# A change to a kernel

A Trainium2 kernel in Tile. Each change is traced through the code before it is run; then its result is given, and at the end why.

## The inputs

From the reference program:

~~~python
D_MODEL = 1024
BATCH = 1
SEQ = 1024
DEPTH = 2
N_MIXERS = 2
N_S5_LAYERS = (DEPTH + 1) // 2
N_ATTN_LAYERS = DEPTH // 2
N_META = 16
GRID_W = 64
HEAD_DIM = 64
N_Q_HEADS = D_MODEL // HEAD_DIM
N_KV_HEADS = N_Q_HEADS // 4
Q_PER_KV = N_Q_HEADS // N_KV_HEADS
QKV_WIDTH = (N_Q_HEADS + 2 * N_KV_HEADS) * HEAD_DIM
QUERY_BLOCK = 128
ROPE_THETA = 10000.0
ROPE_AXIS_DIM = HEAD_DIM // 2
QK_EPS = 1e-6
S5_GROUP_CH = 16
S5_GROUPS = D_MODEL // S5_GROUP_CH
S5_STATE = 64
S5_DT_MIN = 1e-3
S5_DT_MAX = 1e-1
D_FF = -(-8 * D_MODEL // (3 * 256)) * 256
LN_EPS = 1e-5
DEEPNORM_ALPHA = (2.0 * DEPTH) ** 0.25
DEEPNORM_BETA = (8.0 * DEPTH) ** -0.25
kernel_name = "hybrid_s5_gqa_deepnorm_encoder"
~~~

The reference program's inputs, by name, type and shape:

~~~text
x: float32 [1, 1024, 1024]
meta_tokens: float32 [16, 1024]
s5_lambda_re: float32 [1, 2, 64, 64]
s5_lambda_im: float32 [1, 2, 64, 64]
s5_log_dt: float32 [1, 2, 64]
s5_b_re: float32 [1, 2, 64, 64, 16]
s5_b_im: float32 [1, 2, 64, 64, 16]
s5_c_re: float32 [1, 2, 64, 16, 64]
s5_c_im: float32 [1, 2, 64, 16, 64]
s5_d: float32 [1, 1024]
s5_w_glu: float32 [1, 1024, 1024]
s5_w_out: float32 [1, 1024, 1024]
attn_w_qkv: float32 [1, 1024, 1536]
attn_q_gain: float32 [1, 64]
attn_k_gain: float32 [1, 64]
attn_w_out: float32 [1, 1024, 1024]
ffn_w_gate: float32 [2, 1024, 2816]
ffn_w_up: float32 [2, 1024, 2816]
ffn_w_down: float32 [2, 2816, 1024]
ln_gain: float32 [2, 2, 1024]
ln_bias: float32 [2, 2, 1024]
~~~

## The kernel

This version passes the check below. Parts that the changes do not touch are left out, as marked.

~~~python
import math
from contextlib import ExitStack
import concourse.bass as bass
import concourse.tile as tile
from concourse import mybir
from concourse._compat import with_exitstack
from concourse.masks import make_identity
FP32 = mybir.dt.float32
FP32R = mybir.dt.float32r
INT32 = mybir.dt.int32
ACTF = mybir.ActivationFunctionType
ALU = mybir.AluOpType
PSUM = bass.MemoryType.PSUM
L = 1040
D = 1024
# ... lines 16 to 25 stand in the diff
def bc(ap, dim, n):
    a = ap.unsqueeze(dim)
    shape = list(a.shape)
    shape[dim] = n
    return a.to_broadcast(shape)
class Pools:
    def __init__(self, tc):
        self.tc = tc
        self.open = {}
    def __call__(self, name, bufs=1, **kw):
        cm = self.tc.tile_pool(name=name, bufs=bufs, **kw)
        p = cm.__enter__()
        self.open[name] = cm
        return p
    def close(self, *names):
        for n in names:
            self.open.pop(n).__exit__(None, None, None)
    def close_all(self):
        for n in list(self.open)[::-1]:
            self.close(n)
def exp_parts(nc, pool, x, shape, name):
    V = nc.vector
    magic = 1.5 * 2.0 ** 23
    n = pool.tile(shape, FP32, name=name + "n")
    f = pool.tile(shape, FP32, name=name + "f")
    q = pool.tile(shape, FP32, name=name + "q")
    i2 = pool.tile(shape, INT32, name=name + "i")
    e = pool.tile(shape, FP32, name=name + "e")
    em = pool.tile(shape, FP32, name=name + "m")
    p2 = i2.bitcast(FP32)
    ts, stt = V.tensor_scalar, V.scalar_tensor_tensor
    M, AD, SU = ALU.mult, ALU.add, ALU.subtract
    ops = [
        lambda: ts(out=x, in0=x, scalar1=-87.0, scalar2=88.0, op0=ALU.max, op1=ALU.min),
        lambda: ts(out=n, in0=x, scalar1=1.0 / math.log(2.0), scalar2=magic, op0=M, op1=AD),
        lambda: ts(out=n, in0=n, scalar1=magic, scalar2=None, op0=SU),
        lambda: stt(out=f, in0=n, scalar=-0.693359375, in1=x, op0=M, op1=AD),
        lambda: stt(out=f, in0=n, scalar=2.12194440054690583e-4, in1=f, op0=M, op1=AD),
        lambda: ts(out=i2, in0=n, scalar1=127.0, scalar2=2.0 ** 23, op0=AD, op1=M),
        lambda: ts(out=q, in0=f, scalar1=1.0 / 5040.0, scalar2=None, op0=M),
    ]
    for c in (720.0, 120.0, 24.0, 6.0, 2.0, 1.0):
        ops.append(lambda c=c: stt(out=q, in0=q, scalar=1.0 / c, in1=f, op0=AD, op1=M))
    ops += [
        lambda: stt(out=e, in0=q, scalar=1.0, in1=p2, op0=AD, op1=M),
        lambda: V.tensor_tensor(out=q, in0=q, in1=p2, op=M),
        lambda: stt(out=em, in0=p2, scalar=1.0, in1=q, op0=SU, op1=AD),
    ]
    return (e, em), ops
def split_const(x, bits, n):
    out = []
    for _ in range(n - 1):
        m, e = math.frexp(x)
        c = math.ldexp(math.floor(m * 2 ** bits), e - bits)
        out.append(c)
        x -= c
    out.append(x)
    return out
def cmul(nc, out_r, out_i, ar, ai, br, bi, t1, t2, eng=None):
    V = eng or nc.vector
    V.tensor_tensor(out=t1, in0=ar, in1=br, op=ALU.mult)
    V.tensor_tensor(out=t2, in0=ai, in1=bi, op=ALU.mult)
    V.tensor_tensor(out=out_r, in0=t1, in1=t2, op=ALU.subtract)
    V.tensor_tensor(out=t1, in0=ar, in1=bi, op=ALU.mult)
    V.tensor_tensor(out=t2, in0=ai, in1=br, op=ALU.mult)
# ... lines 91 to 103 stand in the diff
    U = Uv(acc)
    tab = P("s5_tab")
    tab2 = P("s5_tab2")
    gp = P("s5_g", bufs=2)
    pw_p = P("s5_pw")
    xin = P("s5_xin", bufs=2)
    p1 = P("s5_in")
    xg_p = P("s5_xg")
    pc = P("s5_pc")
    ldt = pc.tile([64, 2], FP32, name="ldt")
    lre3 = pc.tile([64, 2, 64], FP32, name="lre")
    lim3 = pc.tile([64, 2, 64], FP32, name="lim")
    nc.sync.dma_start(out=lre3, in_=a["s5_lambda_re"][0].rearrange("d g p -> g d p"))
    nc.sync.dma_start(out=lim3, in_=a["s5_lambda_im"][0].rearrange("d g p -> g d p"))
    with nc.allow_non_contiguous_dma(reason="small"):
        nc.scalar.dma_start(out=ldt, in_=a["s5_log_dt"][0].rearrange("d g -> g d"))
    dsr = p1.tile([64, CH], FP32, name="dsr")
    def load_param(x):
        r = p1.tile([128, 2048], FP32, tag="raw", name="raw_" + x)
        for i, part in enumerate(("re", "im")):
            h, src = r[64 * i:64 * i + 64], a[f"s5_{x}_{part}"][0]
            if x == "b":
                nc.sync.dma_start(out=h.rearrange("g (d x) -> g d x", d=2), in_=src.rearrange("d g p c -> g d (p c)"))
            else:
                for d in range(2):
                    nc.sync.dma_start(out=h.rearrange("g (c d p) -> g c d p", c=CH, d=2)[:, :, d, :], in_=src[d])
        return r
    XK = {}
    def load_x(q):
        XK[q] = xin.tile([128, T, 256], FP32, tag="XK", name="XK")
        cs = slice(256 * q, 256 * q + 256)
        nc.sync.dma_start(out=XK[q][2:], in_=a["x"][0, 0:1008, cs].rearrange("(k t) d -> k t d", t=T))
        nc.sync.dma_start(out=XK[q][0:2], in_=a["meta_tokens"][:, cs].rearrange("(k t) d -> k t d", t=T))
    XT = xg_p.tile([128, T, CH], FP32, name="XT")
    load_x(0)
    raw_b = load_param("b")
    load_x(1)
    for k in range(2):
        nc.sync.dma_start(out=XT[64 * k:64 * k + 64],
                          in_=a["x"][0, 1008 + T * k:1008 + T * k + T, :].rearrange("t (g c) -> g t c", c=CH))
    def xg_copy(p, n):
        XG = xg_p.tile([128, 4 * n, T, CH], FP32, tag=f"XG{n}", name="XG", bufs=1 if n > 1 else 2)
        src = XK[p // 4][:, :, 64 * (p % 4):64 * (p % 4) + 64 * n]
        A.copy(out=XG, in_=src.rearrange("k t (g c) -> k g t c", c=CH))
        return XG
    def x_main(p, XG):
        b = bank()
        for j in range(4):
            transpose(b[:, 128 * j:128 * j + 128], XG[:, j].rearrange("k t c -> k (t c)"))
        A.copy(out=U[:, 4 * p:4 * p + 4, 0:128], in_=b.rearrange("p (g k) -> p g k", g=4))
    def x_tail():
        b = bank()
        transpose(b[:, :128], XT.rearrange("p t c -> p (t c)"))
        A.copy(out=U[:, :, 128:130], in_=b[:, :128].rearrange("p (k g) -> p g k", k=2))
    def param_T(x, raw):
        PT = tab.tile([128, 2, G, CH], FP32, name=x + "T")
        for h in range(4):
            b = bank()
            for c4 in range(4):
                c = 4 * h + c4
                transpose(b[:, c4 * 128:c4 * 128 + 128], raw[:, c::CH] if x == "b" else raw[:, c * 128:c * 128 + 128])
            A.copy(out=PT[:, :, :, 4 * h:4 * h + 4], in_=b.rearrange("p (c i g) -> p i g c", c=4, g=G))
        return PT[:, 0], PT[:, 1]
    load_x(2)
    raw_c = load_param("c")
    nc.sync.dma_start(out=dsr, in_=a["s5_d"][0].rearrange("(g c) -> g c", c=CH))
    load_x(3)
    A.preload_act_table_set("silu_and_others")
    shp = [64, 128]
    magic = 1.5 * 2.0 ** 23
    t = {n: pc.tile(shp, FP32, name=n) for n in
         ("xr", "th", "kk", "sn", "sh", "cm", "nr", "t1", "t2", "rden")}
    lre = lre3.rearrange("g d p -> g (d p)")
    lim = lim3.rearrange("g d p -> g (d p)")
    dt_, ops = exp_parts(nc, pc, ldt, [64, 2], "dt")
    for o in ops:
        o()
    for src, dst in ((lre3, t["xr"]), (lim3, t["th"])):
        V.tensor_tensor(out=dst.rearrange("g (d p) -> g d p", d=2), in0=src, in1=bc(dt_[0], 2, 64), op=ALU.mult)
    (mag, em), ops = exp_parts(nc, pc, t["xr"], shp, "mg")
    th, kk = t["th"], t["kk"]
    red = [
        lambda: V.tensor_scalar(out=kk, in0=th, scalar1=1.0 / (2.0 * math.pi), scalar2=magic, op0=ALU.mult, op1=ALU.add),
        lambda: V.tensor_scalar(out=kk, in0=kk, scalar1=magic, scalar2=None, op0=ALU.subtract),
    ]
    for c in split_const(2.0 * math.pi, 9, 4):
        red.append(lambda c=c: V.scalar_tensor_tensor(out=th, in0=kk, scalar=-c, in1=th, op0=ALU.mult, op1=ALU.add))
    red.append(lambda: V.tensor_scalar(out=th, in0=th, scalar1=-3.1415925, scalar2=3.1415925, op0=ALU.max, op1=ALU.min))
    red.append(lambda: A.activation(out=t["sh"], in_=th, func=ACTF.Sin, scale=0.5))
    red.append(lambda: A.activation(out=t["sn"], in_=th, func=ACTF.Sin))
    red.append(lambda: V.tensor_tensor(out=t["t1"], in0=lre, in1=lre, op=ALU.mult))
    red.append(lambda: V.tensor_tensor(out=t["t2"], in0=lim, in1=lim, op=ALU.mult))
    red.append(lambda: V.tensor_tensor(out=t["t1"], in0=t["t1"], in1=t["t2"], op=ALU.add))
    red.append(lambda: V.reciprocal(out=t["rden"], in_=t["t1"]))
    XG0 = xg_copy(0, 4)
    for i in range(max(len(red), len(ops))):
        for lst in (red, ops):
            if i < len(lst):
                lst[i]()
    for p in range(4):
        x_main(p, XG0[:, 4 * p:4 * p + 4])
    AC = pc.tile([64, 4, 128], FP32, name="AC")
    cm, nr, sh, sn, t1, t2, rden = (t[n] for n in ("cm", "nr", "sh", "sn", "t1", "t2", "rden"))
    V.scalar_tensor_tensor(out=cm, in0=sh, scalar=-2.0, in1=sh, op0=ALU.mult, op1=ALU.mult)
    V.tensor_tensor(out=AC[:, 1], in0=mag, in1=sn, op=ALU.mult)
    V.scalar_tensor_tensor(out=nr, in0=cm, scalar=1.0, in1=em, op0=ALU.add, op1=ALU.mult)
    V.tensor_tensor(out=nr, in0=nr, in1=cm, op=ALU.add)
    V.tensor_scalar(out=AC[:, 0], in0=nr, scalar1=1.0, scalar2=None, op0=ALU.add)
    u1 = pc.tile(shp, FP32, name="u1")
    u2 = pc.tile(shp, FP32, name="u2")
    V.tensor_tensor(out=t1, in0=nr, in1=lre, op=ALU.mult)
    V.tensor_tensor(out=t2, in0=AC[:, 1], in1=lim, op=ALU.mult)
    V.tensor_tensor(out=u1, in0=AC[:, 1], in1=lre, op=ALU.mult)
    V.tensor_tensor(out=u2, in0=nr, in1=lim, op=ALU.mult)
    V.tensor_tensor(out=t1, in0=t1, in1=t2, op=ALU.add)
    V.tensor_tensor(out=u1, in0=u1, in1=u2, op=ALU.subtract)
    V.tensor_tensor(out=AC[:, 2], in0=t1, in1=rden, op=ALU.mult)
    V.tensor_tensor(out=AC[:, 3], in0=u1, in1=rden, op=ALU.mult)
    acT = pw_p.tile([128, 4, G], FP32, name="acT")
# ... lines 223 to 232 stand in the diff
    PO.memset(PW[:, 0, 0], 1.0)
# ... lines 234 to 239 stand in the diff
        x_main(4 + p, XG1[:, 4 * p:4 * p + 4])
    for n in (1, 2, 4):
        s1 = w1[:, :n * G].rearrange("p (n g) -> p n g", g=G)
        s2 = w2[:, :n * G].rearrange("p (n g) -> p n g", g=G)
# ... lines 244 to 250 stand in the diff
        parts = [(rs, src[rs, 0, sl], src[rs, 1, sl]) for rs, sl in ((fw, sf), (bw, sb))]
        for rs, re, im in parts:
            eng.tensor_tensor(out=dst[1][rs], in0=re, in1=im, op=ALU.add)
            eng.tensor_tensor(out=dst[2][rs], in0=im if sign > 0 else re, in1=re if sign > 0 else im, op=ALU.subtract)
        yield
        for rs, re, im in parts:
            A.copy(out=dst[0][rs], in_=re)
    for _ in tables(V, G3, PW, slice(8, 0, -1), slice(1, 9), 1):
        pass
    Cr, Ci = param_T("c", raw_c)
    dsk = tab.tile([CH, G], FP32, name="dsk")
    b = bank()
    transpose(b[:CH, :G], dsr)
    A.copy(out=dsk, in_=b[:CH, :G])
    Cs = tab.tile([128, G, CH], FP32, name="Cs")
    xs_p = P("s5_xs", side="right")
    XS = xs_p.tile([128, NK, 2, G], FP32, name="XS")
    PO.memset(XS[:, 0], 0.0)
    NB = 4
    def g_batch(gb):
        gs = slice(NB * gb, NB * gb + NB)
# ... lines 272 to 279 stand in the diff
        V.tensor_tensor(out=k2, in0=k1, in1=k2, op=ALU.subtract)
        V.tensor_tensor(out=k3, in0=k1, in1=k3, op=ALU.add)
        W = gp.tile([128, NB, 2, 128], FP32, tag="W", name="W")
        for c2, src in enumerate((k2, k3)):
            b = bank()
            for j in range(NB):
                transpose(b[:, j * 128:(j + 1) * 128], src[:, j].rearrange("p s c -> p (s c)"))
            A.copy(out=W[:, :, c2, :], in_=b.rearrange("p (g m) -> p g m", g=NB))
        return W
    def x_batch(gb, W):
        for j0 in range(0, NB, 2):
            b = psx.tile([128, 2, 512], FP32, tag="bx", name="bx")
            g = NB * gb + j0
            for j in range(2):
                for c2 in range(2):
                    PE.matmul(b[0:64, j, c2 * NK:c2 * NK + NK - 1], W[:, j0 + j, c2, 0:64], U[:, g + j, 0:NK - 1],
# ... lines 296 to 311 stand in the diff
    def E(c2, g):
        return Eh[2 * g // G][:, c2, g % (G // 2)]
    def e_batch(gb):
        gs = slice(NB * gb, NB * gb + NB)
        g0 = NB * gb % (G // 2)
        q_r, q_s, q_d = (bc(q[:, :, gs].rearrange("p s g -> p g s"), 3, CH) for q in E3)
        c_r, c_i, c_s = (bc(c[:, gs], 2, T) for c in (Cr, Ci, Cs))
        er, ei = (Eh[2 * gb // NG][:, i, g0:g0 + NB] for i in range(2))
        PO.tensor_tensor(out=ek, in0=c_s, in1=q_r, op=ALU.mult)
        PO.tensor_tensor(out=er, in0=c_i, in1=q_s, op=ALU.mult)
        PO.tensor_tensor(out=er, in0=ek, in1=er, op=ALU.subtract)
# ... lines 323 to 341 stand in the diff
        W = Wn
    for q in range(4):
# ... lines 344 to 353 stand in the diff
    A.mul(SB[:, 1, 1], PW[:, 1, 8], -1.0)
    P.close("s5_pw", "s5_g", "s5_tab2")
    Eh[1] = P("s5_e1", side="right").tile([128, 2, G // 2, T, CH], FP32, name="E1")
    rp = P("s5_r")
    TA = rp.tile([128, 2, G], FP32, name="TA")
    TS = rp.tile([128, 2, G], FP32, name="TS")
    def inside(gb):
        gs = slice(NB * gb, NB * gb + NB)
        dI = rp.tile([CH, NB, CH], FP32, tag="dI", name="dI")
        PO.tensor_tensor(out=dI, in0=bc(ident[:CH, :CH], 1, NB), in1=bc(dsk[:, gs], 2, CH), op=ALU.mult)
        yield 2
        b = bank()
        for j in range(NB):
            g = NB * gb + j
            for c2, src in enumerate((Br, Bi)):
                for d in range(2):
                    r = slice(64 * d, 64 * d + 64)
                    PE.matmul(b[32 * d:32 * d + CH, j * 128:(j + 1) * 128], src[r, g],
                              E(c2, g)[r].rearrange("p s c -> p (s c)"), start=(c2 == 0), stop=(c2 == 1))
        yield 6
        Z = rp.tile([CH, NB, 2 * T - 1, CH], FP32, tag="Z", name="Z", bufs=2)
        bv = b[:64].rearrange("p (g s c) -> p g s c", g=NB, s=T)
        f0 = rp.tile([CH, NB, CH], FP32, tag="f0", name="f0")
        A.copy(out=f0, in_=bv[0:16, :, 0, :])
        A.copy(out=Z[:, :, 0:T, :], in_=bv[32:48])
        A.copy(out=Z[:, :, T:, :], in_=bv[0:16, :, 1:T, :])
        PO.tensor_tensor(out=dI, in0=dI, in1=f0, op=ALU.add)
        PO.tensor_tensor(out=Z[:, :, T - 1, :], in0=Z[:, :, T - 1, :], in1=dI, op=ALU.add)
        yield 8
        M0 = rp.tile([128, NB, 128], FP32, tag="M0", name="M0", bufs=2)
        Zf = Z.rearrange("p g s c -> p g (s c)")
        for t in range(T):
            o = (T - 1 - t) * CH
            nc.sync.dma_start(out=M0[CH * t:CH * t + CH], in_=Zf[:, :, o:o + 128])
        yield Y_AT
        banks = []
        for j0 in range(0, NB, 2):
            b = bank()
            for j in range(2):
                PE.matmul(b[:, j * NK:(j + 1) * NK], M0[:, j0 + j], U[:, NB * gb + j0 + j, :], start=True, stop=True)
            banks.append(b)
        yield Y_AT + 3
        for j0, b in zip(range(0, NB, 2), banks):
            g = NB * gb + j0
# ... lines 398 to 404 stand in the diff
        for cs, cp in [(slice(0, 2), A.copy)] if lo else [(slice(0, 1), A.copy), (slice(1, 2), V.tensor_copy)]:
            cp(out=XS[64:, lo:hi, cs], in_=XS[64:, m1 - 1:m0 - 1 if m0 else None:-1, cs])
            cp(out=XS[64:, m0:m1, cs], in_=t[:, ::-1, cs])
    work = {}
    cuts = [65, 61, 57, 53, 49, 45, 41, 37, 33, 29, 25, 21, 17, 13, 10, 7, 4, 0]
    sw = [(lo, hi) for hi, lo in zip(cuts, cuts[1:])]
    begun = []
    IN = {}
    def inputs(i):
        n = min(4, NK - i)
        t = psc.tile([128, 4, 2, G], FP32, tag="in", name="IN", bufs=2)
        A.copy(out=t[:, :n], in_=XS[:, i:i + n])
        for k in range(n):
            IN[i + k] = t[:, k]
# ... lines 419 to 427 stand in the diff
            if i >= work[gb][1]:
                at = next(work[gb][0], None)
# ... lines 430 to 436 stand in the diff
        V.tensor_tensor(out=TA, in0=SB[:, 0], in1=st, op=ALU.mult)
# ... lines 438 to 447 stand in the diff
            pass
    P.close("s5_r", "s5_tab")
    split = late()
    y_p = P("s5_y", bufs=2)
    assert not sw and len(begun) == 1
    next(begun.pop()[1], None)
    ys = {}
    for ft in range(KT):
        for g0 in range(8 * ft, 8 * ft + 8, 2):
            b = bank()
            for j in range(2):
                g = g0 + j
                for c2 in range(2):
                    PE.matmul(b[:, j * NK:(j + 1) * NK], E(c2, g).rearrange("p s c -> p (s c)"), XS[:, :, c2, g],
                              start=(c2 == 0), stop=(c2 == 1))
            V.tensor_tensor(out=U[:, g0:g0 + 2, :], in0=U[:, g0:g0 + 2, :],
                            in1=b[:, :2 * NK].rearrange("p (g k) -> p g k", g=2), op=ALU.add)
        for _ in range({1: 2, 7: 1}.get(ft, 0)):
            split()
        if ft % 2:
            dst = ydram[(ft - 1) * 128:(ft + 1) * 128].rearrange("(g c) t k -> t c g k", c=CH)
            for t in range(T):
                eng = nc.gpsimd if t % 4 == 3 else nc.sync
                eng.dma_start(out=dst[t], in_=U[16 * t:16 * t + 16, 8 * ft - 8:8 * ft + 8, :])
            if ft < LATE_FT:
                for f in (ft - 1, ft):
# ... lines 474 to 480 stand in the diff
    return y
def gelu(nc, acc, y, ft):
    nc.scalar.activation(out=acc[:, ft, :].rearrange("p (k t) -> p t k", t=T), in_=y, func=ACTF.Gelu)
def Uv(acc):
    return acc.rearrange("p f (g k) -> p (f g) k", k=NK)
class Weights:
    def __init__(self, nc, n_units, n_raw):
        self.nc, self.nu, self.nr = nc, n_units, n_raw
        self.src = []
        self.centre = {}
        self.on_pool = set()
        self.raw = []
        self.unit = []
        self.free = []
        self.base = 0
        self.limit = 10 ** 6
    def add(self, src, shape):
        self.src.append((src, shape))
        self.free.append(False)
        return len(self.src) - 1
    def dma(self):
        while len(self.raw) < min(len(self.src), len(self.unit) + self.nr):
            src, shape = self.src[len(self.raw)]
            r = self.rp.tile([128, 1024], FP32, tag="raw", name="raw")
            if len(shape) == 2:
                r3 = r.rearrange("p (a b) -> p a b", a=shape[0])
                self.nc.sync.dma_start(out=r3, in_=src)
            else:
                self.nc.sync.dma_start(out=r, in_=src)
            self.raw.append(r)
    def split(self):
        n = len(self.unit)
        self.dma()
        r = self.raw[n]
        u = self.up[(n - self.base) % self.nu // (self.nu // 2)].tile([128, 2, 1024], FP32R, tag="unit", name="unit")
        A, V = self.nc.scalar, self.nc.vector
        c = self.centre.get(n, False)
        if c is None:
            m = self.rp.tile([128, 1], FP32, tag="mean", name="mean")
            A.activation(out=u[:, 1], in_=r, func=ACTF.Copy, scale=-1.0 / 1024, accum_out=m)
            c = m
        if c is False:
            A.copy(out=u[:, 0], in_=r)
            E = self.nc.gpsimd if n in self.on_pool else V
            E.tensor_tensor(out=u[:, 1], in0=r, in1=u[:, 0].bitcast(FP32), op=ALU.subtract)
        else:
            w = 1024 // c.shape[1]
            for i in range(c.shape[1]):
                x = slice(w * i, w * i + w)
                A.activation(out=u[:, 0, x], in_=r[:, x], func=ACTF.Identity, bias=c[:, i:i + 1])
                V.scalar_tensor_tensor(out=u[:, 1, x], in0=r[:, x], scalar=c[:, i:i + 1], in1=u[:, 0, x].bitcast(FP32),
                                       op0=ALU.add, op1=ALU.subtract)
        self.unit.append(u)
        self.dma()
    def tick(self):
        n = len(self.unit)
        if n < min(len(self.src), self.limit) and (n < self.nu or self.free[n - self.nu]):
            self.split()
    def get(self, n):
        while len(self.unit) <= n:
            assert len(self.unit) < self.nu or self.free[len(self.unit) - self.nu], (len(self.unit), n)
# ... lines 542 to 557 left out
class Net:
    def __init__(self, nc, tc, P, a):
        self.nc, self.tc, self.P, self.a = nc, tc, P, a
        self.bg = []
        self.ln_s = {}
    def group_done(self, work=HALF, tick=True):
        if tick:
            self.w.tick()
        for it in list(self.bg):
            it[1] -= work
            while it in self.bg and it[1] <= 0:
                self.bg_step(it)
    def bg_step(self, it):
        try:
            it[1] += next(it[0])
        except StopIteration:
            self.bg.remove(it)
    def start(self, gen, key):
        it = [gen, 0, key]
        self.bg.append(it)
        self.bg_step(it)
        return it
    def flush(self, key):
        for it in list(self.bg):
            while it[2] == key and it in self.bg:
                self.bg_step(it)
    def bank(self, name="bk"):
        return self.ps.tile([128, 512], FP32, tag="b", name=name)
# ... lines 586 to 594 left out
    def rstd(self, v, eps, n, pool):
        A, V = self.nc.scalar, self.nc.vector
        y = pool.tile([128, 348], FP32, tag="y", name="rs_y", bufs=2)[:, :n]
        u = pool.tile([128, 348], FP32, tag="u", name="rs_u", bufs=2)[:, :n]
        A.activation(out=y, in_=v, func=ACTF.Ln, bias=eps)
        A.activation(out=y, in_=y, func=ACTF.Exp, scale=-0.5)
        A.activation(out=u, in_=y, func=ACTF.Square)
        V.scalar_tensor_tensor(out=u, in0=v, scalar=eps, in1=u, op0=ALU.add, op1=ALU.mult)
        V.scalar_tensor_tensor(out=u, in0=u, scalar=3.0, in1=y, op0=ALU.subtract, op1=ALU.mult)
        return u
    def ln_square(self, t, o, on_dve=False):
# ... lines 606 to 612 left out
        if o > 1:
            (nc.vector if on_dve else nc.gpsimd).tensor_tensor(out=part, in0=part, in1=sq, op=ALU.add)
    def layer_norm(self, tok, ln, last=False, save=None):
        nc = self.nc
        V, A, PE, PO = nc.vector, nc.scalar, nc.tensor, nc.gpsimd
# ... lines 618 to 622 left out
        yield (3,3,3)[tok] if ln == 1 else 3.0
        v = self.bank()[:, :n]
# ... lines 625 to 630 left out
        def finish(k):
            if not last:
                V.scalar_tensor_tensor(out=self.Hl[:, k, t0:t0 + n], in0=x[k], scalar=bias(k),
                                       in1=self.Hh[:, k, t0:t0 + n].bitcast(FP32), op0=ALU.add, op1=ALU.subtract)
        for k in range(KT):
# ... lines 636 to 640 left out
            if k % 2:
                yield 1.8
        finish(KT - 2)
        finish(KT - 1)
        def residual():
            yield (20.,20.,20.)[tok] if ln == 1 else 28.0
            sz = tp.tile([128, 348], FP32, tag="s", name="lnz", bufs=2)[:, :n]
            for k in range(1, KT):
                PO.tensor_tensor(out=sz, in0=x[0] if k == 1 else sz, in1=x[k], op=ALU.add)
                yield 0.9
            yield 4.0
            mz = self.bank()[:, :n]
            PE.matmul(mz, self.ones, sz, start=True, stop=True)
            for k in range(KT):
                b = self.bias_c[:, 8 * ln + k:8 * ln + k + 1]
                V.scalar_tensor_tensor(out=x[k], in0=x[k], scalar=b, in1=mz, op0=ALU.add, op1=ALU.subtract)
                yield 0.9
# ... lines 658 to 662 left out
    def split(self, k, t0, n):
        x = self.acc[:, k, t0:t0 + n]
        h = self.Hh[:, k, t0:t0 + n]
        self.nc.scalar.copy(out=h, in_=x)
# ... lines 667 to 670 left out
    def terms(self, units, j, tok):
        t0, n = TOK[tok]
        out = []
        for k in range(KT):
            u = self.w.get(units[k // 4])
            c = (k % 4) * 256 + j * 128
            out.append((u[:, 0, c:c + 128], u[:, 1, c:c + 128], self.Hh[:, k, t0:t0 + n], self.Hl[:, k, t0:t0 + n]))
        return out
    def add_square(self, wt, c0):
        v = wt.rearrange("(k p) n -> p k n", p=128)
        return [self.w.add(v[:, 4 * h:4 * h + 4, c0:c0 + 256], (4, 256)) for h in range(2)]
    def linear(self, pairs, evac, after=None, tail=1, phases=None):
        np_ = len(pairs)
        seq = []
        if phases:
            banks = {}
            for n, (prepare, ks) in enumerate(phases):
                prepare(ks)
                for t in range(3):
                    for j in range(2):
                        if n == 0:
                            banks[j, t] = self.bank()[:, :TOK[t][1]]
# ... lines 693 to 704 left out
        for i, j, t, end in seq:
            b = self.bank()[:, :TOK[t][1]]
# ... lines 707 to 713 left out
    def ffn(self, i, units, ln, last=False, save=None):
        nc = self.nc
        V, A = nc.vector, nc.scalar
        n_ch = NF // 2
        def gate_up(c, gt, f, t):
            ug, uu, _ = units[c]
# ... lines 720 to 722 left out
            bg = self.bank()[:, :n]
            self.prod(bg, self.terms(ug, f, t))
            self.group_done()
            bu = self.bank()[:, :n]
# ... lines 727 to 731 left out
            A.copy(out=gh, in_=sg)
            V.tensor_tensor(out=gt[:, 1, f, t0:t0 + n], in0=sg, in1=gh.bitcast(FP32), op=ALU.subtract)
            self.group_done()
        def down(c, gt, t):
# ... lines 736 to 739 left out
            for o in range(KT):
                b = self.bank()[:, :n]
                tm = []
                for f in range(2):
                    u = self.w.get(ud[f])
                    tm.append((u[:, 0, o * 128:(o + 1) * 128], u[:, 1, o * 128:(o + 1) * 128],
# ... lines 746 to 748 left out
                if c == 0:
                    V.scalar_tensor_tensor(out=x, in0=x, scalar=ALPHA, in1=b, op0=ALU.mult, op1=ALU.add)
                else:
                    V.tensor_tensor(out=x, in0=x, in1=b, op=ALU.add)
# ... lines 753 to 772 left out
    def rope(self, b, t, dst, gcol, rmat, wait=3.0):
        nc = self.nc
        V, A, PE = nc.vector, nc.scalar, nc.tensor
# ... lines 776 to 779 left out
        A.copy(out=raw, in_=b)
        A.activation(out=sq, in_=b, func=ACTF.Square)
        yield wait
        ms = self.bank()[:, :n]
        PE.matmul(ms, self.blk, sq, start=True, stop=True)
        ro = self.bank()[:, :n]
        PE.matmul(ro, rmat, raw, start=True, stop=True)
        u = self.rstd(ms, self.eps_qk, n, tp)
        V.scalar_tensor_tensor(out=raw, in0=raw, scalar=gcol, in1=self.cos[:, t0:t0 + n], op0=ALU.mult, op1=ALU.mult)
        V.tensor_tensor(out=sq, in0=self.sin[:, t0:t0 + n], in1=ro, op=ALU.mult)
        V.tensor_tensor(out=raw, in0=raw, in1=sq, op=ALU.add)
        V.scalar_tensor_tensor(out=dst, in0=raw, scalar=-0.5, in1=u, op0=ALU.mult, op1=ALU.mult)
    def attention(self, rest_v, free):
        nc, P = self.nc, self.P
        V, A, PE, PO = nc.vector, nc.scalar, nc.tensor, nc.gpsimd
        acc, lp = self.acc, self.ln_p
        kps = [P("a_k0", side="right")]
        qp = P("a_q", bufs=3, side="right")
# ... lines 798 to 802 left out
        def rows(par):
            return slice(64 * par, 64 * par + 64)
        def mask_rows(KB):
            PO.memset(KB[64:66, :L].bitcast(FP32), 0.0)
            PO.memset(KB[64:66, L:].bitcast(FP32), MASK)
        def k_stack(j):
# ... lines 809 to 813 left out
            for t0, n in TOK:
                ts = slice(t0, t0 + n)
                A.copy(out=KA[rows(par), ts], in_=k[:, ts])
                yield
                V.tensor_tensor(out=KA[rows(1 - par), ts], in0=k[:, ts], in1=KA[rows(par), ts].bitcast(FP32), op=ALU.subtract)
                yield
            A.copy(out=KA[:, L:], in_=KA[:, :TP - L].bitcast(FP32))
            nc.sync.dma_start(out=KB[:64].bitcast(FP32), in_=KA[rows(par)].bitcast(FP32))
            yield
        def v_stack(j):
            v = self.vf[:, :, 64 * j:64 * j + 64]
            VA = VAs[j] = vp.tile([128, KBS, 128], FP32R, tag="VA", name="VA")
            for n, ks in ((KB_N, slice(0, 4)), (KB_N, slice(4, KBS - 1)), (nkey(KBS - 1), slice(KBS - 1, KBS))):
                A.copy(out=VA[:n, ks, :64], in_=v[:n, ks])
                yield
                PO.tensor_tensor(out=VA[:n, ks, 64:], in0=v[:n, ks], in1=VA[:n, ks, :64].bitcast(FP32), op=ALU.subtract)
                yield
        def q_pair(h):
# ... lines 832 to 834 left out
            for t0, n in TOK:
                ts = slice(t0, t0 + n)
                A.copy(out=QH[:, ts], in_=q[:, ts])
                yield
                PO.tensor_tensor(out=QL[:, ts], in0=q[:, ts], in1=QH[:, ts].bitcast(FP32), op=ALU.subtract)
                yield
            pairs[h // 2] = (QH, QL)
        def q_stack(h):
# ... lines 843 to 845 left out
            PO.memset(QB[64:66].bitcast(FP32), 1.0)
# ... lines 847 to 851 left out
        def first():
# ... lines 853 to 858 left out
            PO.memset(QB[64:66].bitcast(FP32), 1.0)
            A.copy(out=KA[rows(0), :L], in_=k)
            V.tensor_copy(out=QA[rows(0)], in_=q)
            V.tensor_copy(out=QA[rows(1)], in_=q)
            A.copy(out=KB[:64, :L], in_=k)
            V.tensor_tensor(out=KA[rows(1), :L], in0=k, in1=KA[rows(0), :L].bitcast(FP32), op=ALU.subtract)
            V.tensor_tensor(out=QB[:64], in0=q, in1=QA[rows(0)].bitcast(FP32), op=ALU.subtract)
            A.copy(out=KA[:, L:], in_=KA[:, :TP - L].bitcast(FP32))
            A.copy(out=KB[:64, L:], in_=KB[:64, :TP - L].bitcast(FP32))
            qs[0] = (QA, QB)
        def rem_stack(j):
            RA = sp.tile([128, 128], FP32R, tag="RA", name="RA", bufs=1)
            RB = sp.tile([66, 128], FP32R, tag="RB", name="RB", bufs=1)
            PO.memset(RA[:, 64:].bitcast(FP32), 0.0)
            PO.memset(RB[:64, 64:].bitcast(FP32), 0.0)
            PO.memset(RB[64:66].bitcast(FP32), 1.0)
            va, vb = (x[:, :64].rearrange("p (a b n) -> p a b n", a=2, b=2) for x in (RA, RB))
            for hp in range(2):
                q = acc[rows(hp), 2 * j:2 * j + 2, 256 * NP:]
                for r in range(2):
                    A.copy(out=va[rows(r), :, hp], in_=q)
# ... lines 880 to 896 left out
        def scores(k):
# ... lines 898 to 900 left out
            for t in range(3):
                ks = slice(348 * t, 348 * t + 348)
# ... lines 903 to 907 left out
            k.P = k.u.P[k.i] = pp.tile([128, TP], FP32, tag="P", name="P", bufs=4)
            A.activation(out=k.P.rearrange("p (t n) -> p t n", t=3), in_=k.S[:, :, :348], func=ACTF.Exp, bias=k.mx, accum_out=k.l)
        def norm(k):
            V.reciprocal(out=k.l, in_=k.l)
            PO.tensor_scalar(out=k.P, in0=k.P, scalar1=k.l, scalar2=1.0, op0=ALU.mult, op1=ALU.mult)
        def kts(s):
            return range(2 * s, min(2 * s + 2, KBS))
        def turn(u, s):
# ... lines 916 to 923 left out
        def high(u, s):
            m, w, n, full = part(u, s)
            u.ph[s] = pp.tile([128, n], FP32R, tag=f"ph{n}", name="ph", bufs=full)
            A.copy(out=u.ph[s][:m, :w], in_=u.t[s][:m, :w])
# ... lines 928 to 940 left out
        def out_lo(u):
            u.tmp = lp.tile([128, 348], FP32, tag="sq", name="tmp", bufs=4)[:64, :u.w]
            A.copy(out=u.tmp, in_=u.o[64:, :u.w])
        def out(u):
            tmp = u.tmp
            if u.p < NP:
                x = acc[rows(u.h % 2), u.h // 2, 256 * u.p:256 * u.p + 256]
                V.tensor_tensor(out=x, in0=u.o[:64, :u.w], in1=tmp, op=ALU.add)
                return
            o, t4 = (x.rearrange("p (a b n) -> p a b n", a=2, b=2) for x in (u.o[:64, :u.w], tmp))
            for hp in range(2):
                x = acc[rows(hp), 2 * u.j:2 * u.j + 2, 256 * NP:]
                V.tensor_tensor(out=x, in0=o[:, :, hp], in1=t4[:, :, hp], op=ALU.add)
        def run(gen):
            for _ in gen:
                pass
# ... lines 957 to 960 left out
        P.close("ps")
        kps.append(P("a_k1"))
# ... lines 963 to 965 left out
        ps_s = P("ps_s", bufs=2, space=PSUM)
        ps_t = P("ps_t", bufs=2, space=PSUM)
# ... lines 968 to 982 left out
        def piece():
            while extra:
                try:
                    next(extra[0])
# ... lines 987 to 990 left out
        for n, u in enumerate(units):
# ... lines 992 to 996 left out
            turn(u, 0)
# ... lines 998 to 1000 left out
            turn(u, 1)
# ... lines 1002 to 1011 left out
            turn(u, 2)
# ... lines 1013 to 1023 left out
            turn(u, 3)
            low(u, 2)
            turn(u, 4)
# ... lines 1027 to 1040 left out
            if p == 1 and h % 4 < 2 and u.j + 1 < 4:
                extra.append((k_stack, v_stack)[h % 4](u.j + 1))
            if p == 2 and h + 2 < NH:
                if h % 2 == 0:
                    while extra and (h + 2) // 2 not in pairs:
# ... lines 1046 to 1052 left out
        P.close("ps_t", "ps_s", "a_p", "a_s", "a_v", "a_k1", "a_q", "a_k0")
        self.ps = P("ps", bufs=8, space=PSUM)
def whole(nc, tc, a, out):
    P = Pools(tc)
    N = Net(nc, tc, P, a)
    V, A, PE, PO = nc.vector, nc.scalar, nc.tensor, nc.gpsimd
    dr = P("dram", space=bass.MemoryType.DRAM)
    xdram = dr.tile([D, T, NK], FP32, name="xdram")
    xres = dr.tile([D, L], FP32, name="xres")
    hres = dr.tile([D, L], FP32, name="hres")
    ydram = dr.tile([D, T, NK], FP32, name="ydram")
# ... lines 1064 to 1068 left out
    PO.memset(N.ones, 1.0 / D)
    N.eps_ln = con.tile([128, 1], FP32, name="eps_ln")
    PO.memset(N.eps_ln, LN_EPS)
    N.eps_qk = con.tile([128, 1], FP32, name="eps_qk")
    PO.memset(N.eps_qk, QK_EPS)
# ... lines 1074 to 1079 left out
    def ffn_units(i):
        r = []
        for c in range(NF // 2):
            ug = N.add_square(a["ffn_w_gate"][i], 256 * c)
            uu = N.add_square(a["ffn_w_up"][i], 256 * c)
            ud = [w.add(a["ffn_w_down"][i][(2 * c + f) * 128:(2 * c + f + 1) * 128, :], (1024,)) for f in range(2)]
            w.centre.update({n: None for n in ud})
            r.append((ug, uu, ud))
# ... lines 1088 to 1106 left out
    PO.memset(N.blk, 0.0)
    for i in range(2):
        PO.memset(N.blk[64 * i:64 * i + 64, 64 * i:64 * i + 64], 1.0 / 64)
    N.ps = P("ps", bufs=8, space=PSUM)
# ... lines 1111 to 1115 left out
    w.up.append(P("w_unit1", bufs=NU // 2))
    N.ln_p = P("ln", bufs=2, side="right")
    def open_small():
        N.tmp = P("tmp", bufs=3, side="right")
    open_small()
    yst = P("yst", bufs=2, side="right")
    rowp = P("rows", bufs=2, side="right")
# ... lines 1123 to 1135 left out
    def small():
        smr = rowp.tile([68, 128], FP32, name="smr", bufs=1)
        rpm = rowp.tile([128, 128], FP32, name="rpm", bufs=1)
        yield 12.0
# ... lines 1140 to 1145 left out
        yield 3.0
        b = N.bank()
        PE.transpose(b[:, :66], smr[:66], ident[:66, :66])
        V.tensor_copy(out=N.small, in_=b[:, :66])
        yield 3.0
        PE.matmul(b[:, 128:160], N.ones, N.small[:, 32:64], start=True, stop=True)
        bm = rowp.tile([128, 4], FP32, name="bm", bufs=1)
        V.tensor_reduce(out=bm, in_=b[:, 128:160].rearrange("p (l k) -> p l k", k=KT), axis=mybir.AxisListType.X, op=ALU.add)
        V.tensor_tensor(out=N.bias_c.rearrange("p (l k) -> p l k", k=KT),
                        in0=N.small[:, 32:64].rearrange("p (l k) -> p l k", k=KT), in1=bc(bm, 2, KT), op=ALU.subtract)
        V.tensor_scalar(out=N.small[:, :32], in0=N.small[:, :32], scalar1=-0.5, scalar2=None, op0=ALU.mult)
        V.tensor_scalar(out=N.small[:, 64:65], in0=N.small[:, 64:65], scalar1=0.125, scalar2=None, op0=ALU.mult)
        V.tensor_scalar(out=rq, in0=rpm, scalar1=N.small[:, 64:65], scalar2=None, op0=ALU.mult)
        V.tensor_scalar(out=rk, in0=rpm, scalar1=N.small[:, 65:66], scalar2=None, op0=ALU.mult)
    def centre_x():
        yield 6.0
        sx = yst.tile([128, T, NK], FP32, tag="sx", name="sx", bufs=1)
        ys = [load_y(nc.sync, yst, xdram, k) for k in range(2)]
        for k in range(KT):
            yield 3.5
            if k:
                PO.tensor_tensor(out=sx, in0=ys[0] if k == 1 else sx, in1=ys[k], op=ALU.add)
                ys.append(load_y(nc.sync, yst, xdram, (k + 1) % KT))
        ys.append(load_y(nc.sync, yst, xdram, 1))
        yield 8.0
        sf = sx.rearrange("p t k -> p (t k)")
        for t0, n in TOK:
            b = N.bank()[:, :n]
            PE.matmul(b, N.ones, sf[:, t0:t0 + n], start=True, stop=True)
            A.copy(out=sf[:, t0:t0 + n], in_=b)
        for k in range(KT):
            yield 2.6
            xn = yst.tile([128, T, NK], FP32, tag="xn", name="xn", bufs=1).rearrange("p t k -> p (t k)")
            PO.tensor_tensor(out=xn.rearrange("p (k t) -> p t k", t=T), in0=ys[KT + k], in1=sx, op=ALU.subtract)
            nc.gpsimd.dma_start(out=xres[128 * k:128 * k + 128], in_=xn)
            if k + 2 < KT:
                ys.append(load_y(nc.sync, yst, xdram, k + 2))
# ... lines 1183 to 1185 left out
        A.activation(out=sg, in_=b, func=ACTF.Sigmoid)
        x = acc[:, o, t0:t0 + n]
        V.tensor_tensor(out=x, in0=x, in1=sg, op=ALU.mult)
# ... lines 1189 to 1196 left out
    def res_evac(o, t, b):
        t0, n = TOK[t]
        x = acc[:, o, t0:t0 + n]
        V.scalar_tensor_tensor(out=x, in0=x, scalar=ALPHA, in1=b, op0=ALU.mult, op1=ALU.add)
# ... lines 1201 to 1205 left out
    def row_means(wt, units, pool, name, wait, pace):
# ... lines 1207 to 1210 left out
        def gen():
            yield wait
            rows = []
            for k in range(KT + 1):
                if k < KT:
                    rows.append(pool.tile([128, 1024], FP32, tag="rows", name="rows"))
# ... lines 1217 to 1220 left out
                yield pace
# ... lines 1222 to 1225 left out
    N.linear(glu, glu_evac, after=resplit(xres), phases=[(glu_phase, (k, k + 1)) for k in range(0, KT, 2)])
    for key in ("small", "centre", "sout"):
        N.flush(key)
    P.close("rows", "yst")
    N.linear(sout, res_evac, after=lambda t: N.start(N.layer_norm(t, 0), ("ln", t)), tail=2)
    N.gt_p = P("gt", side="right")
    rowp = P("rows", bufs=2, side="right")
# ... lines 1233 to 1235 left out
    P.close("rows")
    P.close("gt")
    P.close("tmp")
    kvp = P("kv", side="right")
    kfp = P("kf", side="right")
    N.kf = kfp.tile([128, 2, L], FP32, name="kf")
    N.vf = kvp.tile([128, KBS, 256], FP32, name="vf")
    tabp = P("ropetab", side="right")
# ... lines 1244 to 1257 left out
    def values(kt, us):
        n = KB_N if kt < KBS - 1 else L - KB_N * (KBS - 1)
        b = N.bank()
        tm = []
        ks = slice(KB_N * kt, KB_N * kt + n)
        for k in range(KT):
            u = w.get(us[k // 4])
            c = (k % 4) * 256
            tm.append((N.Hh[:, k, ks], N.Hl[:, k, ks], u[:, 0, c:c + 256], u[:, 1, c:c + 256]))
        N.prod(b[:n, :256], tm)
        A.copy(out=N.vf[:n, kt, :], in_=b[:n, :256])
    A.preload_act_table_set("natural_log_exp_and_others")
    for t in range(3):
        flush_ln(t)
        for j in range(2):
            b = N.bank()[:, :TOK[t][1]]
# ... lines 1274 to 1282 left out
    P.close("w_unit1")
# ... lines 1284 to 1290 left out
    def free():
# ... lines 1292 to 1294 left out
        P.close("H")
    N.attention(rest, free)
    w.limit = len(w.src)
    P.close("ropetab", "kf", "kv")
    w.up.append(P("w_unit1", bufs=NU // 2))
# ... lines 1300 to 1303 left out
    N.linear(aout, res_evac, after=lambda t: N.start(N.layer_norm(t, 2), ("ln", t)), tail=2)
    N.gt_p = P("gt", side="right")
    N.ffn(1, f1, 3, last=True)
    outp = P("outp", bufs=3, side="right")
    for t in range(3):
# ... lines 1309 to 1311 left out
        while c0 < t0 + n:
            m = min(128, t0 + n - c0)
            ot = outp.tile([128, D], FP32, tag="ot", name="ot")
            for h in range(2):
                b = N.bank()
                for f in range(4):
                    PE.transpose(b[:m, f * 128:(f + 1) * 128], acc[:, 4 * h + f, c0:c0 + m], ident)
                if h:
                    A.copy(out=ot[:m, 512:], in_=b[:m])
# ... lines 1321 to 1345 left out
def kernel(**inputs):
    import numpy as _np
    import concourse.bacc as _bacc
    from concourse.bass_utils import run_bass_kernel_spmd as _run
# ... lines 1350 to 1362 left out
~~~

## The check

Each version is built for the chip and then run in the instruction-level simulator with its race detector on. The run must end, and the outputs must be finite and agree with the reference within bounds. A version can fail by a data race, a semaphore race, a deadlock, NaN or inf, wrong values, a read of memory that it has not written, or a refusal by the build. The simulator fills memory that was never written with NaN and refuses most reads of bytes that still belong to an earlier tile. Tile gives a tile its slot at its first write; tiles of one tag take their slots in the order in which the code first writes them, while other ready work may be reordered; a deadlock over slots is found when the kernel is built.

## Change 1, to the kernel above

~~~diff
--- before.py
+++ after.py
@@ -16,10 +16,9 @@
 KT = 8
 G = 64
 LATE_FT = 4
-EARLY = 4
 Y_AT = 18
 X_AT, E_AT = 2, 10
-E_PACE, L_PACE = 7.9, 6.2
+E_PACE, L_PACE, L_AT = 6.0, 6.2, 10
 CH = 16
 T = 8
 NK = L // T
@@ -91,13 +90,10 @@
     V.tensor_tensor(out=out_i, in0=t1, in1=t2, op=ALU.add)
 def s5_phase(nc, tc, P, a, ident, acc, xres, ydram, late):
     V, A, PE, PO = nc.vector, nc.scalar, nc.tensor, nc.gpsimd
-    ps = [P("s5_ps", bufs=3, space=PSUM)]
-    psx = P("s5_psx", space=PSUM)
-    pst = P("s5_pst", space=PSUM)
-    turn = [0]
+    ps = P("s5_ps", bufs=4, space=PSUM)
+    psx = P("s5_psx", bufs=2, space=PSUM)
     def bank(name="b"):
-        turn[0] += 1
-        return ps[turn[0] % 5 // 3 if len(ps) > 1 else 0].tile([128, 512], FP32, tag="b", name=name)
+        return ps.tile([128, 512], FP32, tag="b", name=name)
     def transpose(out, x):
         n = x.shape[0]
         PE.transpose(out, x, ident[:n, :n])
@@ -223,10 +219,6 @@
     b = bank()
     for k in range(4):
         transpose(b[:, k * 64:k * 64 + 64], AC[:, k, :])
-    Br, Bi = param_T("b", raw_b)
-    x_tail()
-    Hs = tab2.tile([128, G, CH], FP32, name="Hs")
-    PO.tensor_tensor(out=Hs, in0=Br, in1=Bi, op=ALU.add)
     w1 = pw_p.tile([128, 512], FP32, name="w1")
     w2 = pw_p.tile([128, 512], FP32, name="w2")
     PW = pw_p.tile([128, 2, 9, G], FP32, name="PW")
@@ -234,6 +226,10 @@
     PO.memset(PW[:, 1, 0], 0.0)
     V.tensor_copy(out=PW[:, :, 1], in_=b[:, :128].rearrange("p (k g) -> p k g", k=2))
     A.copy(out=acT, in_=b[:, :256].rearrange("p (k g) -> p k g", k=4))
+    Br, Bi = param_T("b", raw_b)
+    x_tail()
+    Hs = tab2.tile([128, G, CH], FP32, name="Hs")
+    PO.tensor_tensor(out=Hs, in0=Br, in1=Bi, op=ALU.add)
     P.close("s5_pc")
     XG1 = xg_copy(4, 4)
     for p in range(4):
@@ -244,7 +240,7 @@
         cmul(nc, PW[:, 0, n + 1:2 * n + 1], PW[:, 1, n + 1:2 * n + 1],
              PW[:, 0, 1:n + 1], PW[:, 1, 1:n + 1],
              bc(PW[:, 0, n], 1, n), bc(PW[:, 1, n], 1, n), s1, s2)
-    G3 = [tab2.tile([128, T, G], FP32, name="G0")] + [pst.tile([128, T, G], FP32, name=f"G{i}") for i in (1, 2)]
+    G3 = [tab2.tile([128, T, G], FP32, name=f"G{i}") for i in range(3)]
     E3 = [tab.tile([128, T, G], FP32, name=f"E{i}") for i in range(3)]
     fw, bw = slice(0, 64), slice(64, 128)
     def tables(eng, dst, src, sf, sb, sign):
@@ -272,8 +268,7 @@
         shp = [128, NB, T, CH]
         q_r, q_s, q_d = (bc(q[:, :, gs].rearrange("p s g -> p g s"), 3, CH) for q in G3)
         h_r, h_i, h_s = (bc(h[:, gs], 2, T) for h in (Br, Bi, Hs))
-        k1 = pst.tile(shp, FP32, tag="k1", name="k1")
-        k2, k3 = (gp.tile(shp, FP32, tag=f"k{i}", name=f"k{i}") for i in (2, 3))
+        k1, k2, k3 = (gp.tile(shp, FP32, tag=f"k{i}", name=f"k{i}") for i in range(3))
         V.tensor_tensor(out=k1, in0=h_s, in1=q_r, op=ALU.mult)
         V.tensor_tensor(out=k2, in0=h_i, in1=q_s, op=ALU.mult)
         V.tensor_tensor(out=k3, in0=h_r, in1=q_d, op=ALU.mult)
@@ -296,16 +291,16 @@
                               start=True, stop=True)
                     PE.matmul(b[64:128, j, c2 * NK:c2 * NK + NK - 1], W[:, j0 + j, c2, 64:128], U[:, g + j, NK - 1:0:-1],
                               start=True, stop=True)
-            for c2 in range(2):
-                A.copy(out=XS[:, 1:NK, c2, g:g + 2],
-                       in_=b[:, :, c2 * NK:c2 * NK + NK - 1].rearrange("p g k -> p k g"))
+            A.copy(out=XS[:, 1:NK, :, g:g + 2],
+                   in_=b[:, :, :2 * NK].rearrange("p g (c k) -> p k c g", c=2)[:, :NK - 1])
     PC = pw_p.tile([128, 2, T, G], FP32, name="PC")
     s1 = w1.rearrange("p (n g) -> p n g", g=G)
     s2 = w2.rearrange("p (n g) -> p n g", g=G)
     def out_side():
-        PO.tensor_tensor(out=Cs, in0=Cr, in1=Ci, op=ALU.add)
-        cmul(nc, PC[:, 0], PC[:, 1], PW[:, 0, 0:8], PW[:, 1, 0:8], bc(acT[:, 2], 1, T), bc(acT[:, 3], 1, T), s1, s2, eng=PO)
-        yield from tables(PO, E3, PC, slice(0, 8), slice(7, None, -1), -1)
+        cmul(nc, PC[:, 0], PC[:, 1], PW[:, 0, 0:8], PW[:, 1, 0:8], bc(acT[:, 2], 1, T), bc(acT[:, 3], 1, T), s1, s2)
+        for _ in tables(V, E3, PC, slice(0, 8), slice(7, None, -1), -1):
+            pass
+        V.tensor_tensor(out=Cs, in0=Cr, in1=Ci, op=ALU.add)
     NG = G // NB
     ek = tab.tile([128, NB, T, CH], FP32, name="ek")
     Eh = {}
@@ -323,19 +318,18 @@
         PO.tensor_tensor(out=ei, in0=c_r, in1=q_d, op=ALU.mult)
         PO.tensor_tensor(out=ei, in0=ei, in1=ek, op=ALU.subtract)
     W = g_batch(0)
-    side = out_side()
     for gb in range(NG):
         p = 8 + gb - X_AT
         if 8 <= p < NG:
             x_main(p, nxg)
-        if gb in (1, 6):
-            next(side, None)
         if gb == E_AT:
             P.close("s5_xg", "s5_in", "s5_xin")
             Eh[0] = P("s5_e0", side="right").tile([128, 2, G // 2, T, CH], FP32, name="E0")
-            for b in range(EARLY):
-                e_batch(b)
-        Wn = g_batch(gb + 1) if gb + 1 < NG else None
+        if gb + 1 < NG:
+            Wn = g_batch(gb + 1)
+        else:
+            Wn = None
+            out_side()
         if 7 <= p < NG - 1:
             nxg = xg_copy(p + 1, 1)
         x_batch(gb, W)
@@ -344,10 +338,10 @@
         dst = xres[q * 256:q * 256 + 256].rearrange("(g c) t k -> t c g k", c=CH)
         for t in range(T):
             nc.sync.dma_start(out=dst[t], in_=U[16 * t:16 * t + 16, 16 * q:16 * q + 16, :])
-    P.close("s5_pst", "s5_psx")
-    ps.append(P("s5_ps2", bufs=2, space=PSUM))
+    P.close("s5_psx")
     psc = P("s5_psc", space=PSUM)
-    SBT = psc.tile([128, 3, 2, G], FP32, name="SB")
+    psw = P("s5_psw", space=PSUM)
+    SBT = psc.tile([128, 4, 2, G], FP32, name="SB")
     SB, TB = SBT[:, :2], SBT[:, 2]
     A.copy(out=SB[:, 0], in_=bc(PW[:, 0, 8], 1, 2))
     A.copy(out=SB[:, 1, 0], in_=PW[:, 1, 8])
@@ -398,7 +392,7 @@
             A.copy(out=U[:, g:g + 2, :], in_=b[:, :2 * NK].rearrange("p (g k) -> p g k", g=2))
     def swap(lo, hi):
         n = hi - lo
-        t = bank().rearrange("p (k c g) -> p k c g", c=2, g=G)[64:, :n]
+        t = psw.tile([128, 4, 2, G], FP32, tag="t", name="t")[64:, :n]
         m0, m1 = NK - hi, NK - lo
         A.copy(out=t, in_=XS[64:, lo:hi])
         yield
@@ -419,9 +413,9 @@
     inputs(2)
     for i in range(2, NK):
         for gb in range(NG):
-            if i == 2 + int(E_PACE * (gb - EARLY)):
+            if i == 2 + int(E_PACE * gb):
                 e_batch(gb)
-            l0 = 3 + int(L_PACE * gb)
+            l0 = L_AT + int(L_PACE * gb)
             if i == l0:
                 work[gb] = [inside(gb), l0]
         for gb in list(work):
@@ -430,7 +424,7 @@
                 if at is None:
                     del work[gb]
                 else:
-                    work[gb][1] = 3 + int(L_PACE * gb) + at
+                    work[gb][1] = L_AT + int(L_PACE * gb) + at
         if i % 4 == 2 and i + 4 < NK:
             inputs(i + 4)
         st, nx, bi = XS[:, i - 1], XS[:, i], IN.pop(i)
@@ -438,10 +432,10 @@
         V.tensor_tensor(out=TB, in0=SB[:, 1], in1=st, op=ALU.mult)
         V.tensor_tensor(out=TS, in0=TA, in1=bi, op=ALU.add)
         V.tensor_tensor(out=nx, in0=TS, in1=TB[:, ::-1], op=ALU.add)
-        if sw and len(begun) < 2 and i > NK // 2:
+        if sw and not begun and i > NK // 2:
             begun.append((sw[0][0], swap(*sw.pop(0))))
             next(begun[-1][1])
-        while begun and NK - 1 - begun[0][0] <= i - 1:
+        if begun and NK - 1 - begun[0][0] <= i - 1:
             next(begun.pop(0)[1], None)
     for gb in list(work):
         for _ in work.pop(gb)[0]:
@@ -474,7 +468,7 @@
                     ys[f] = load_y(nc.scalar, y_p, ydram, f)
                 for f in (ft - 1, ft):
                     gelu(nc, acc, ys[f], f)
-    P.close("s5_e1", "s5_e0", "s5_xs", "s5_psc", "s5_ps2", "s5_ps", "s5_y")
+    P.close("s5_e1", "s5_e0", "s5_xs", "s5_psw", "s5_psc", "s5_ps", "s5_y")
 def load_y(eng, pool, src, ft, tag="y"):
     y = pool.tile([128, T, NK], FP32, tag=tag, name="y", bufs=2 if tag == "y" else 1)
     eng.dma_start(out=y, in_=src[ft * 128:(ft + 1) * 128])
~~~

### Trace

**1. Hunks in order.**
- Constants: EARLY goes, E_PACE becomes 6.0, L_AT = 10 is new.
- PSUM pools: s5_ps has 4 buffers, s5_psx has 2, s5_pst is gone, and bank() uses one pool.
- param_T("b"), x_tail and Hs move below the PW and acT copies.
- G1, G2 and k1 move from PSUM to SBUF.
- x_batch does one copy in place of two.
- out_side runs on Vector, as a plain function called at the last gb.
- Early e_batch calls are dropped.
- SBT grows to 4 rows. swap takes its tile from a new pool s5_psw. begun holds one swap at most.
- The close list changes.

**2. PSUM banks.** First phase: s5_ps has 4 one-bank slots, and the bx tile [128, 2, 512] fp32 is 4096 B, two banks, times 2 buffers. 4 + 4 = 8 of 8. After `P.close("s5_psx")`: SBT is 4·2·64·4 = 2048 B, one bank; IN has two one-bank slots; psw has one. 4 + 3 + 1 = 8. The final closes run psw, psc, ps, the reverse of opening. It fits exactly.

**3. The moved param_T.** Is anything read before it is written? Apart from the Hs add itself, which moves with them and stands after `param_T("b")`, the first reader of Br, Bi and Hs is g_batch(0), which stands far below. AC is still read by the transposes before `P.close("s5_pc")`. Bank `b` is now drained into PW and acT before param_T takes four banks, which eases slot pressure. raw_c shares the single raw slot with raw_b and is freed by param_T("b")'s transposes; those depend only on raw_b, ident and a free bank, none of which waits on raw_c. No cycle.

**4. out_side.** Does the call run its body, or only make a generator? The new body has cmul, `for _ in tables(...): pass` and a tensor_tensor, with no yield of its own, so it executes. The call is made when gb + 1 < NG is false, gb = 15. It writes E3 and Cs; the first e_batch is at i = 2 of the scan, afterwards. PC, w1, w2 and PW lie in s5_pw, closed only after SB is built. Each tables call pairs inputs on the same partition half (0:64 or 64:128), so no Vector instruction has SBUF inputs in two quadrants, the case that the Trainium skill's Vector page warns of. W = Wn is None only after the last x_batch.

**5. The merged copy.** `b[:, :, :2 * NK].rearrange("p g (c k) -> p k c g", c=2)[:, :NK - 1]`: 260 columns split as c = 2, k = 130; the slice keeps k = 0..128. Matmuls write 0..128 for c2 = 0 and 130..258 for c2 = 1. Columns 129 and 259 are unwritten and unread. Output XS[:, 1:130, :, g:g+2] is [128, 129, 2, 2], the same shape as the input, with three free dimensions. The values equal those of the two old copies.

**6. Scan timing.** e_batch(gb) fires at 2 + 6gb: 2, 8, …, 92 for gb = 15. inside(gb) starts at 10 + int(6.2gb): 10, 16, …, 103, and reads E two steps later: 12, 18, …, 105. E always comes first in the code. The last copy to U is at 103 + 21 = 124, and leftovers are flushed after the loop. E0 is opened at gb = 10, once x_main has reached p = 15 at gb = 9; its first write is later.

**7. Banks held across yields.** Can four slots run dry? One bank of gb is held over offsets 2 to 6, and two over 18 to 21. At a pace of 6.2 the two-bank windows of gb-3 and gb-2 lie near -0.6..2.4 and 5.6..8.6 on gb's clock. At most 1 + 2 = 3 are live, below 4.

**8. swap.** First: i = 66 takes (61, 65), and the finish needs 129 - 61 = 68 ≤ i - 1, so i = 69. Next: 57 begins at 70 and ends at 73. This goes on every four steps: 13 at 114/117, then 10 at 118/120, 7 at 121/123, 4 at 124/126. The last, lo = 0, begins at 127 and needs i = 130, so it stays. 17 entries are used; `assert not sw and len(begun) == 1` holds. At i = 69 rows 65..68 are overwritten only after row 69 was computed from row 68. The psw slot is freed before each next begin, and n ≤ 4 fits the tile. TB = SBT[:, 2] is unchanged by the fourth row.

**9. SBUF growth.** G1 and G2 add 4096 B, k1 in two buffers adds 4096 B. Peak, with XS and the x pools open:
- tab 8192·2 + 256 + 4096 + 6144 + 2048 = 28928
- tab2 4096 + 6144 = 10240
- s5_g 2·(6144 + 4096) = 20480
- s5_pw 1024 + 4096 + 4608 + 4096 = 13824
- xin 16384; s5_in 8256; xg 512 + 8192 + 4096 = 12800
- XS 66560; acc 33280, reading it as 8·1040 fp32

The sum is 210752 B. The Trainium skill's SBUF page gives about 208 KiB usable, leaving about 2,100 B for the constants.

**10. Do the constants fit?** Ones and ident take 512 B each, and the two eps tiles a few bytes more, about 1.1 KB. blk, small and bias_c would bring this near 2.0 KB, still inside. rq and rk, 512 B each, would pass the limit if they are in the same pool. Their allocation lines are left out. The unchanged scan-phase peak with E1 and s5_r is 194304 + 13312 = 207616 B plus constants, so the passing code does not settle it. The printed tiles fit; the margin is the one open risk.

**11. Operands.** k1 and G now sit in SBUF for Vector, which is legal. No GpSimd instruction gained a PSUM operand. turn, pst, side and EARLY have no printed users left.

**12. Weighing.** Order, indices, banks and slots all close. The riskiest new access is the swap tile in one slot, closed by `if sw and not begun and i > NK // 2`. The remaining doubt is a refusal for SBUF space, resting on lines not printed. The forecast is a pass.

Verdict before the run: it passes the check (chance of passing: 66 in 100).

### Result

The version passed the check. It also gave the right result on a Trainium2 chip.

## Why change 1 passed

A near version deadlocked:

~~~text
DeadlockException: Deadlock detected!
Tile b_1928 (needed by I-1929, InstTensorCopy from kernel.py::396) is waiting for a slot of tag 'b' (without tag= or offset=, a tile's tag is its name) of pool 's5_ps' (bufs=4); all of that tag's slots are held by b_1871, b_1874, b_1896, b_1907.
If the tiles on a line above must be live at the same time, raise bufs= for their tag or give some of them another tag.
  line 1351, in kernel: with tile.TileContext(nc) as tc:
~~~

From that version to this one:

~~~diff
--- before.py
+++ after.py
@@ -341,4 +341,5 @@
     P.close("s5_psx")
     psc = P("s5_psc", space=PSUM)
+    psw = P("s5_psw", space=PSUM)
     SBT = psc.tile([128, 4, 2, G], FP32, name="SB")
     SB, TB = SBT[:, :2], SBT[:, 2]
@@ -392,5 +393,5 @@
     def swap(lo, hi):
         n = hi - lo
-        t = bank().rearrange("p (k c g) -> p k c g", c=2, g=G)[64:, :n]
+        t = psw.tile([128, 4, 2, G], FP32, tag="t", name="t")[64:, :n]
         m0, m1 = NK - hi, NK - lo
         A.copy(out=t, in_=XS[64:, lo:hi])
@@ -432,8 +433,8 @@
         V.tensor_tensor(out=TS, in0=TA, in1=bi, op=ALU.add)
         V.tensor_tensor(out=nx, in0=TS, in1=TB[:, ::-1], op=ALU.add)
-        if sw and len(begun) < 2 and i > NK // 2:
+        if sw and not begun and i > NK // 2:
             begun.append((sw[0][0], swap(*sw.pop(0))))
             next(begun[-1][1])
-        while begun and NK - 1 - begun[0][0] <= i - 1:
+        if begun and NK - 1 - begun[0][0] <= i - 1:
             next(begun.pop(0)[1], None)
     for gb in list(work):
@@ -468,5 +469,5 @@
                 for f in (ft - 1, ft):
                     gelu(nc, acc, ys[f], f)
-    P.close("s5_e1", "s5_e0", "s5_xs", "s5_psc", "s5_ps", "s5_y")
+    P.close("s5_e1", "s5_e0", "s5_xs", "s5_psw", "s5_psc", "s5_ps", "s5_y")
 def load_y(eng, pool, src, ft, tag="y"):
     y = pool.tile([128, T, NK], FP32, tag=tag, name="y", bufs=2 if tag == "y" else 1)
~~~

The weak point is how many `s5_ps` banks are live when a swap begins, since `s5_ps` has four slots. In the near version `swap` took its tile with `bank()`, and `len(begun) < 2` let two swaps stand open.

At i = 67, gb = 6 (l0 = 47) holds two banks from 65 to 68, gb = 9 (l0 = 65) has just taken one, and the swap begun at 66 holds one until 69. The second swap needs a fifth.

The message fits: from b_1907, sixteen matmuls and four Vector instructions lead to b_1928. I-1929 is `A.copy(out=t, in_=XS[64:, lo:hi])`. From b_1896, one copy, one tile and eight DMAs (gb = 8) lead to b_1907. The copies that free the slots stand later in the code, at 68 (gb = 6), 69 (the first swap) and 71 (gb = 9). The reported deadlock shows that they were not issued first; the message does not say why.

Here `psw.tile(...)` takes swaps out of `s5_ps`, leaving at most 2 + 1 = 3 live. `if sw and not begun and i > NK // 2` keeps one swap open for the one psw slot. The rule, that a tile waits until a slot of its tag is free, comes from the message. The old passing kernel kept two swaps open over five banks, 3 + 2; its own margin is not recounted here.

The trace in hindsight. The forecast was right, and steps 7, 8 and 12 decided it: at most three `s5_ps` banks live, one swap begun only after the last ended, closed by `not begun`. The recounts agree: begins 66, 70, …, 114, 118, 121, 124, 127; 17 entries; banks 8 of 8 in both phases; 210752 B against about 208 KiB, about 2,100 B left; 194304 + 13312 = 207616 B.

Step 10 rested on left-out allocations, and step 9 on a guessed size for `acc`. The pass settles that doubt: the space suffices, though the exact remainder stays unknown.

To carry over. When a change alters bank counts or moves a tile held across yields into another PSUM pool, list by loop trip every tile of that tag still live, including each generator open at once, and compare the largest count with `bufs`.
